# A change to a kernel

A Trainium2 kernel in raw Bass. Each change is traced through the code before it is run; then its result is given, and at the end why.

## The inputs

From the reference program:

~~~python
D_MODEL = 1024
BATCH = 1
SEQ = 2048
DEPTH = 1
DEC_BATCH = 8
DEC_SEQ = 8
PAST_LEN = 2048
PAGE_SIZE = 128
HEAD_DIM = 64
N_HEADS = D_MODEL // HEAD_DIM
N_HEADS_A = N_HEADS // 2
N_HEADS_B = N_HEADS - N_HEADS_A
D_A = N_HEADS_A * HEAD_DIM
D_B = N_HEADS_B * HEAD_DIM
N_IN = 3 * D_A + 3 * D_B + N_HEADS_A
_SPLITS = (D_A, 2 * D_A, 3 * D_A, 3 * D_A + D_B, 3 * D_A + 2 * D_B, 3 * D_A + 3 * D_B)
ROPE_DIM = HEAD_DIM // 4
ROPE_THETA = 500000.0
D_FF = 4 * D_MODEL
DILATED_PAIRS = ((128, 1), (512, 4), (2048, 16))
WIN_MAX = 2048
MAX_DIL = 16
Q_BLOCK = 128
RMS_EPS = 1e-6
NEG_INF = -1e30
FORGET_BIAS = 8.0
kernel_name = 'hybrid_fox_dilated_decoder_step'
_drawn_inputs = setup_inputs
def setup_inputs(seed: int = 0) -> dict:
    key = jax.random.key(seed)
    ks = jax.random.split(key, 20)
    n_pages = PAST_LEN // PAGE_SIZE
    n_used = DEC_BATCH * n_pages
    n_pool = n_used + n_used // 4
    wb = min(WIN_MAX, PAST_LEN)
    nrm = jax.random.normal
    f32 = jnp.float32
    return {
        'x_prompt': nrm(ks[0], (BATCH, SEQ, D_MODEL), f32),
        'x_sample': nrm(ks[1], (DEC_BATCH, DEC_SEQ, D_MODEL), f32),
        'cache_k': nrm(ks[2], (DEPTH, n_pool, PAGE_SIZE, N_HEADS_A, HEAD_DIM), f32),
        'cache_v': nrm(ks[3], (DEPTH, n_pool, PAGE_SIZE, N_HEADS_A, HEAD_DIM), f32),
        'cache_logf': jax.nn.log_sigmoid(FORGET_BIAS + 0.5 * nrm(ks[4], (DEPTH, n_pool, PAGE_SIZE, N_HEADS_A), f32)),
        'state_win_k': nrm(ks[5], (DEPTH, DEC_BATCH, wb, N_HEADS_B, HEAD_DIM), f32),
        'state_win_v': nrm(ks[6], (DEPTH, DEC_BATCH, wb, N_HEADS_B, HEAD_DIM), f32),
        'page_table': jax.random.permutation(ks[7], n_pool)[:n_used].reshape(DEC_BATCH, n_pages).astype(jnp.int32),
        'g_attn': 1.0 + 0.02 * nrm(ks[8], (DEPTH, D_MODEL), f32),
        'w_in': nrm(ks[9], (DEPTH, D_MODEL, N_IN), f32) * D_MODEL ** -0.5,
        'b_f': FORGET_BIAS + 0.1 * nrm(ks[10], (DEPTH, N_HEADS_A), f32),
        'g_qa': 1.0 + 0.02 * nrm(ks[11], (DEPTH, HEAD_DIM), f32),
        'g_ka': 1.0 + 0.02 * nrm(ks[12], (DEPTH, HEAD_DIM), f32),
        'g_qb': 1.0 + 0.02 * nrm(ks[13], (DEPTH, HEAD_DIM), f32),
        'g_kb': 1.0 + 0.02 * nrm(ks[14], (DEPTH, HEAD_DIM), f32),
        'w_o': nrm(ks[15], (DEPTH, D_MODEL, D_MODEL), f32) * D_MODEL ** -0.5,
        'g_mlp': 1.0 + 0.02 * nrm(ks[16], (DEPTH, D_MODEL), f32),
        'w_up': nrm(ks[17], (DEPTH, D_MODEL, D_FF), f32) * D_MODEL ** -0.5,
        'w_down': nrm(ks[18], (DEPTH, D_FF, D_MODEL), f32) * D_FF ** -0.5,
    }
def setup_inputs(seed=0):
    import zlib
    import numpy as np
    out = dict(_drawn_inputs(seed))
    spreads = {}
    factors = {'cache_logf': 8.0,
     'g_attn': 2.923,
     'g_qa': 8.0,
     'g_ka': 3.126,
     'g_qb': 8.0,
     'g_kb': 2.927,
     'g_mlp': 3.181}
    for name, (base, spread) in spreads.items():
        noise = np.random.default_rng([zlib.crc32(name.encode()), seed]).standard_normal(out[name].shape)
        drawn = base * np.exp(spread * noise) if base else spread * noise
        out[name] = __import__('jax').numpy.asarray(drawn.astype(out[name].dtype))
    for name, factor in factors.items():
        out[name] = (out[name] * factor).astype(out[name].dtype)
    return out
~~~

## The kernel

This version passes the check below. Parts that the changes do not touch are left out, as marked.

~~~python
from contextlib import ExitStack
import numpy as np
import concourse.bass as bass
from concourse import mybir
F32 = mybir.dt.float32
F32R = mybir.dt.float32r
BF16 = mybir.dt.bfloat16
I32 = mybir.dt.int32
ALU = mybir.AluOpType
ACT = mybir.ActivationFunctionType
AX_X = mybir.AxisListType.X
ds = bass.ds
P = 128
D_MODEL = 1024
# ... lines 15 to 21 left out
D_G = HEADS * HD
# ... lines 23 to 25 left out
N_TILES = TILES + 1
ROWS = N_TILES * P
N_SAMPLE = DEC_BATCH * DEC_SEQ
N_FA = HEADS
# ... lines 30 to 32 left out
class Phase:
# ... lines 34 to 47 left out
    def sem(self, name):
        self.held.append(self.nc.alloc_semaphore(f"{self.name}_{name}"))
# ... lines 50 to 70 left out
PASS_COLS = 2 * D_G
W_COLS = PASS_COLS + N_FA
def project(nc, c, dram):
    w_in = dram["w_in"]
    pieces = [[(0, 2 * D_G, D_G), (D_G, 5 * D_G, D_G + N_FA)],
              [(0, 0, PASS_COLS)],
              [(0, 3 * D_G, PASS_COLS)]]
    dests = [(dram["v_a"], dram["v_b"]), (dram["q_a"], dram["k_a"]), (dram["q_b"], dram["k_b"])]
    PAIRS = TILES // 2
    width = [W_COLS, PASS_COLS, PASS_COLS]
    with Phase(nc, "proj") as ph:
        w_in_slot = ph.sb("w_raw", [P, 2, W_COLS])
        w_hi = ph.sb("w_hi", [P, 2, KC * W_COLS], F32R)
        w_lo = ph.sb("w_lo", [P, 2, KC * W_COLS], F32R)
        x_in = ph.sb("x_in", [P, 2, D_MODEL])
        xg = ph.sb("xg", [P, D_MODEL])
        x_hi = ph.sb("x_hi", [P, 2, D_MODEL], F32R)
        x_lo = ph.sb("x_lo", [P, 2, D_MODEL], F32R)
        z = ph.sb("z", [P, 2, PASS_COLS])
        sq = ph.sb("sq", [P, W_COLS])
        junk = ph.sb("junk", [P, W_COLS])
        zt_more = ph.sb("zt", [P, 2, PASS_COLS])
        zt_hi = [junk[:, 0:PASS_COLS], zt_more[:, 0, :]]
        zt_lo = [xg[:, :], zt_more[:, 1, :]]
        w_raw = [w_in_slot[:, 0, :], w_in_slot[:, 1, :], sq[:, :], junk[:, :]]
        W_SLOTS = len(w_raw)
        gains = ph.sb("gains", [P, 2, 2, HD])
        g_attn = ph.sb("g_attn", [P, KC])
        b_f = ph.sb("b_f", [P, N_FA])
        rope = ph.sb("rope", [P, 2, N_TILES, 16])
        turn = ph.sb("turn", [P, 2, 16, 16])
        sums = ph.sb("sums", [P, N_TILES])
        mean = ph.sb("mean", [P, N_TILES])
        rstd = ph.sb("rstd", [P, N_TILES])
        head_sum = ph.sb("head_sum", [P, 16])
        head_mean = ph.sb("head_mean", [P, 16])
        head_rstd = ph.sb("head_rstd", [P, 16])
        minus_half = ph.sb("minus_half", [P, 16])
        fa = ph.sb("fa", [P, N_TILES * N_FA])
        lf_t = ph.sb("lf_t", [P, 5, N_TILES * N_FA])
        t_ps = [ph.ps(f"t{j}", [P, D_MODEL]) for j in range(2)]
        z_ps = [ph.ps(f"z{j}", [P, PASS_COLS]) for j in range(2)]
        consts = ph.sem("consts")
        pool_set = ph.sem("pool_set")
        w_loaded = ph.sems("w_loaded", 4)
        w_hi_done = ph.sem("w_hi_done")
        w_split = ph.sem("w_split")
        x_loaded = ph.sems("x_loaded")
        x_turned = ph.sem("x_turned")
        squared = ph.sem("squared")
        mean_done = ph.sem("mean_done")
        rstd_done = ph.sem("rstd_done")
        xg_done = ph.sem("xg_done")
        hi_done = ph.sem("hi_done")
        lo_done = ph.sem("lo_done")
        xt_kept = ph.sems("xt_kept")
        xt_loaded = ph.sems("xt_loaded")
        product = ph.sem("product")
        z_out = ph.sem("z_out")
        fa_out = ph.sem("fa_out")
        sq_z = ph.sem("sq_z")
        hsum = ph.sem("hsum")
        hmean = ph.sem("hmean")
        hrstd = ph.sem("hrstd")
        z_normed = ph.sem("z_normed")
        z_gained = ph.sem("z_gained")
        turned = ph.sem("turned")
        z_final = ph.sem("z_final")
        z_sent = ph.sems("z_sent")
        zt_turned = ph.sem("zt_turned")
        zt_hi_done = ph.sem("zt_hi_done")
        zt_lo_done = ph.sem("zt_lo_done")
        zt_sent = ph.sems("zt_sent")
        lf = ph.sem("lf")
        lf_exp = ph.sem("lf_exp")
        lf_sent = ph.sem("lf_sent")
        before_done = ph.sem("before_done")
        c_summed = ph.sem("c_summed")
        c_out = ph.sem("c_out")
# ... lines 150 to 155 stand in the diff
        def xt_use(p, i, j):
            return (N_TILES * (p - 1) + j) // 2 + i
        def zt_at(p, i, j):
            r = TILES * (p - 1) + 2 * i + j
            return r, r % 2, r // 2
        def w_slot(p, k):
            return k % W_SLOTS if p == 0 else 0
        def w_arrived(eng, p, k):
            if p == 0:
                eng.wait_ge(w_loaded[k % W_SLOTS], 16 * 2 * (k // W_SLOTS + 1))
            else:
                eng.wait_ge(w_loaded[0], 16 * (2 * KC // W_SLOTS + KC * (p - 1) + 1 + k))
        def w_part(w, p, k):
            return w[:, p % 2, ds(k * W_COLS, width[p])]
        @block.sync
        def _(sp):
            def load_w(p, k):
                for d0, s0, n in pieces[p]:
                    sp.dma_start(w_raw[w_slot(p, k)][:, d0:d0 + n], w_in[ds(k * P, P), s0:s0 + n])\
                        .then_inc(w_loaded[w_slot(p, k)], 16)
            def load_x(t, i, j):
                n, slot, _use = at(0, i, j)
                sp.wait_ge(x_turned, n + 1)
                sp.wait_ge(squared, n + 1)
                sp.dma_start(x_in[:, slot, :], dram["x"][ds(t * P, P), :]).then_inc(x_loaded[slot], 16)
            def keep_xt(i, j):
                n, slot, _use = at(0, i, j)
                sp.wait_ge(hi_done, n + 1)
                sp.wait_ge(lo_done, n + 2)
                rows = ds((2 * i + j) * P, P)
                sp.dma_start(dram["xt"][0, rows, :], x_hi[:, slot, :].bitcast(F32)).then_inc(xt_kept[slot], 16)
                sp.dma_start(dram["xt"][1, rows, :], x_lo[:, slot, :].bitcast(F32)).then_inc(xt_kept[slot], 16)
            def load_xt(p, i, j):
                n, slot, _use = at(p, i, j)
                sp.wait_ge(product, n + 1)
                rows = ds((2 * i + j) * P, P)
                sp.dma_start(x_hi[:, slot, :].bitcast(F32), dram["xt"][0, rows, :]).then_inc(xt_loaded[slot], 16)
                sp.dma_start(x_lo[:, slot, :].bitcast(F32), dram["xt"][1, rows, :]).then_inc(xt_loaded[slot], 16)
            def store_z(p, i, j):
                n, slot, _use = at(p, i, j)
                if p == 0:
                    sp.wait_ge(z_out, 4 + 2 * (n + 1))
                else:
                    sp.wait_ge(z_final, n - N_TILES + 1)
                for q in range(2):
                    sp.dma_start(dests[p][q][ds((2 * i + j) * P, P), :],
                                 z[:, slot, q * D_G:(q + 1) * D_G]).then_inc(z_sent[slot], 16)
            def store_zt(p, i, j):
                r, slot, _use = zt_at(p, i, j)
                sp.wait_ge(zt_lo_done, r + 3)
                cols = ds((2 * i + j) * P, P)
                for half, tile in ((0, zt_hi), (1, zt_lo)):
                    sp.dma_start(dram["zt"][half, p - 1, :, cols].rearrange("(b p) t -> p b t", p=P),
                                 tile[slot].rearrange("p (b t) -> p b t", t=P)).then_inc(zt_sent[slot], 16)
            sp.sem_inc(x_turned, 2)
            sp.sem_inc(squared, 2)
            for slot in range(2):
                sp.sem_inc(z_sent[slot], 32)
                sp.sem_inc(zt_sent[slot], 32)
            load_x(0, 0, 0)
            load_x(1, 0, 1)
            for k in range(W_SLOTS):
                load_w(0, k)
            sp.dma_start(g_attn[:, :], dram["g_attn"]).then_inc(consts, 16)
            sp.dma_start(b_f[:, :], dram["b_f"].partition_broadcast(P)).then_inc(consts, 16)
            for n, name in enumerate(("g_qa", "g_ka", "g_qb", "g_kb")):
                sp.dma_start(gains[:, n // 2, n % 2, :],
                             dram[name].partition_broadcast(P)).then_inc(consts, 16)
            for n, name in enumerate(("rope_cos", "rope_sin")):
                sp.dma_start(rope[:, n, :, :],
# ... lines 226 to 244 left out
            sp.wait_ge(xt_kept[1], 32 * PAIRS)
            load_xt(1, 0, 0)
            store_z(0, PAIRS - 1, 1)
            load_xt(1, 0, 1)
            store_z(0, PAIRS, 0)
            sp.wait_ge(lf, LF_STEPS)
            sp.dma_start(dram["logf"].rearrange("(t p) h -> p t h", p=P),
                         c["logf"][:, :].rearrange("p (t h) -> p t h", h=HEADS)).then_inc(lf_sent, 16)
            for p in (1, 2):
                for j in range(2):
                    if p == 2 and j == 0:
                        store_zt(1, PAIRS - 1, 1)
                    load_xt(p, 0, j + 2)
                    store_z(p, 0, j)
                if p == 1:
                    sp.wait_ge(w_split, KC * 2)
                    load_w(2, 0)
                    sp.wait_ge(c_out, 2)
                    sp.dma_start(dram["negc"].rearrange("h (a n) -> h a n", a=2), x_in[0:HEADS, :, :])\
                        .then_inc(c_sent, 16)
                for i in range(1, PAIRS - 1):
                    for j in range(2):
                        store_zt(p, i, j - 2)
                        load_xt(p, i, j + 2)
                        store_z(p, i, j)
                    if p == 1:
                        sp.wait_ge(w_split, KC * 2 + i)
                        load_w(2, i)
                store_zt(p, PAIRS - 1, -2)
                load_xt(p, PAIRS, 0)
                store_z(p, PAIRS - 1, 0)
                if p == 1:
                    sp.wait_ge(w_split, KC * 2 + PAIRS - 1)
                    load_w(2, PAIRS - 1)
                store_zt(p, PAIRS - 1, -1)
                if p == 1:
                    load_xt(2, 0, 0)
                store_z(p, PAIRS - 1, 1)
                store_zt(p, PAIRS - 1, 0)
                if p == 1:
                    load_xt(2, 0, 1)
                store_z(p, PAIRS, 0)
            store_zt(2, PAIRS - 1, 1)
            uses = 3 * N_TILES
            sp.wait_ge(z_sent[0], 32 + 32 * ((uses + 1) // 2))
            sp.wait_ge(z_sent[1], 32 + 32 * (uses // 2))
            for slot in range(2):
                sp.wait_ge(zt_sent[slot], 32 + 32 * TILES)
            sp.wait_ge(lf_sent, 16)
            sp.wait_ge(c_sent, 16)
        @block.scalar
        def _(act):
            def hi_w(p, k):
                w_arrived(act, p, k)
                act.activation(w_part(w_hi, p, k), w_raw[w_slot(p, k)][:, 0:width[p]],
                               ACT.Copy).then_inc(w_hi_done, 1)
            def hi_x(i, j):
                n, slot, use = at(0, i, j)
                act.wait_ge(x_loaded[slot], 16 * (use + 1))
                act.wait_ge(squared, n + 2)
                act.activation(junk[:, 0:D_MODEL], x_in[:, slot, :], ACT.Square,
                               accum_out=sums[:, ds(2 * i + j, 1)]).then_inc(squared, 1)
                act.wait_ge(xg_done, 2 * (n + 1))
                act.wait_ge(product, n + 1)
                if use > 0:
                    act.wait_ge(xt_kept[slot], 32 * use)
                act.activation(x_hi[:, slot, :], xg[:, :], ACT.Copy).then_inc(hi_done, 1)
            def scale(p, i, j):
                n, slot, use = at(p, i, j)
                if p == 0:
# ... lines 315 to 323 stand in the diff
                    for q in range(2):
                        act.activation(sq[:, q * D_G:(q + 1) * D_G], z[:, slot, q * D_G:(q + 1) * D_G],
                                       ACT.Square).then_inc(sq_z, 1)
            def hi_zt(p, i, j):
                r, slot, use = zt_at(p, i, j)
                act.wait_ge(zt_turned, r + 1)
                act.wait_ge(zt_sent[slot], 32 * (use + 1))
                act.activation(zt_hi[slot].bitcast(F32R), t_ps[slot][:, :], ACT.Copy).then_inc(zt_hi_done, 1)
            act.sem_inc(z_out, 4)
            for k in range(KC):
                hi_w(0, k)
            act.wait_ge(w_split, KC)
            hi_x(0, 0)
            hi_x(0, 1)
            scale(0, 0, 0)
            hi_x(0, 2)
            scale(0, 0, 1)
            for i in range(0, PAIRS - 1):
                hi_x(i, 3)
                scale(0, i, 2)
                hi_w(1, i)
                hi_x(i, 4)
                scale(0, i, 3)
            hi_w(1, PAIRS - 1)
            scale(0, PAIRS, 0)
            act.wait_ge(lf, 2)
            act.activation(lf_t[:, 1, :], lf_t[:, 0, :], ACT.Exp).then_inc(lf_exp, 1)
            for p in (1, 2):
                if p == 2:
                    hi_zt(1, PAIRS - 1, 1)
                scale(p, 0, 0)
                scale(p, 0, 1)
                if p == 1:
                    hi_w(2, 0)
                for i in range(1, PAIRS):
                    hi_zt(p, i, -2)
                    scale(p, i, 0)
                    hi_zt(p, i, -1)
                    scale(p, i, 1)
                    if p == 1:
                        hi_w(2, i)
                hi_zt(p, PAIRS, -2)
                scale(p, PAIRS, 0)
            hi_zt(2, PAIRS - 1, 1)
        @block.gpsimd
        def _(pool):
            pool.sem_inc(lo_done, 1)
            pool.memset(minus_half[:, :], -0.5).then_inc(pool_set, 1)
            pool.wait_ge(consts, 16 * 8)
            for g in range(2):
                pool.tensor_scalar(gains[:, g, 0, :], gains[:, g, 0, :], HD ** -0.5, None,
                                   ALU.mult).then_inc(pool_set, 1)
            pool.wait_ge(pool_set, 3)
            def lo_x(i, j):
                n, slot, _use = at(0, i, j)
                pool.wait_ge(mean_done, n + 1)
                pool.tensor_tensor(rstd[:, ds(2 * i + j, 1)], mean[:, ds(2 * i + j, 1)],
                                   minus_half[:, 0:1], ALU.pow).then_inc(rstd_done, 1)
                pool.wait_ge(hi_done, n + 1)
                pool.tensor_tensor(x_lo[:, slot, :], xg[:, :], x_hi[:, slot, :].bitcast(F32),
                                   ALU.subtract).then_inc(lo_done, 1)
            def norm(p, i, j):
                n, slot, _use = at(p, i, j)
                m = n - N_TILES
                zs = z[:, slot, :]
                pool.wait_ge(z_out, 4 + 2 * (n + 1))
                pool.wait_ge(hmean, m + 1)
                pool.tensor_tensor(head_rstd[:, :], head_mean[:, :], minus_half[:, :],
                                   ALU.pow).then_inc(hrstd, 1)
                pool.wait_ge(z_normed, m + 1)
                for q in range(2):
                    part = zs[:, q * D_G:(q + 1) * D_G].rearrange("p (h d) -> p h d", d=HD)
                    last = q == 1 and p == 1
                    op = pool.tensor_tensor(part, part, gains[:, p - 1, q:q + 1, :].to_broadcast([P, HEADS, HD]),
                                            ALU.mult)
                    op.then_inc(z_final if last else z_gained, 1)
                if p == 1:
                    return
                b = m - N_TILES
                pool.wait_ge(z_gained, N_TILES + 2 * (b + 1))
                zh = zs.rearrange("p (h d) -> p h d", d=HD)
                def table(a, d0, d1):
                    return rope[:, a, ds(2 * i + j, 1), d0:d1].to_broadcast([P, 16, d1 - d0])
                pool.tensor_tensor(turn[:, 0, :, :], zh[:, :, 0:16], table(0, 0, 16), ALU.mult).then_inc(turned, 1)
                pool.tensor_tensor(turn[:, 1, :, 0:8], zh[:, :, 8:16], table(1, 0, 8), ALU.mult).then_inc(turned, 1)
                pool.tensor_tensor(turn[:, 1, :, 8:16], zh[:, :, 0:8], table(1, 8, 16), ALU.mult)\
                    .then_inc(turned, 1)
                pool.wait_ge(turned, 3 * (b + 1))
                pool.tensor_tensor(zh[:, :, 0:16], turn[:, 0, :, :], turn[:, 1, :, :], ALU.add)\
                    .then_inc(z_final, 1)
            for i in range(0, PAIRS):
                for j in range(2):
                    lo_x(i, j)
            lo_x(PAIRS, 0)
            for p in (1, 2):
                for i in range(0, PAIRS):
                    for j in range(2):
                        norm(p, i, j)
                norm(p, PAIRS, 0)
        @block.vector
        def _(dve):
            def lo_w(p, k):
                dve.wait_ge(w_hi_done, KC * p + k + 1)
                dve.tensor_tensor(w_part(w_lo, p, k), w_raw[w_slot(p, k)][:, 0:width[p]],
                                  w_part(w_hi, p, k).bitcast(F32), ALU.subtract).then_inc(w_split, 1)
            def gain_x(i, j):
                n, slot, _use = at(0, i, j)
                dve.wait_ge(x_turned, n + 3)
                dve.wait_ge(lo_done, n + 1)
                for q in range(2):
                    dve.tensor_tensor(xg[:, q * 512:(q + 1) * 512].rearrange("p (k m) -> p k m", m=P),
                                      t_ps[slot][:, q * 512:(q + 1) * 512].rearrange("p (k m) -> p k m", m=P),
                                      g_attn[:, 4 * q:4 * q + 4].unsqueeze(2).to_broadcast([P, 4, P]),
                                      ALU.mult).then_inc(xg_done, 1)
            def mean_x(i, j):
                n, _slot, _use = at(0, i, j)
                dve.wait_ge(squared, n + 3)
                dve.tensor_scalar(mean[:, ds(2 * i + j, 1)], sums[:, ds(2 * i + j, 1)], 1.0 / D_MODEL, EPS,
                                  ALU.mult, ALU.add).then_inc(mean_done, 1)
            def forget(i, j):
# ... lines 444 to 450 stand in the diff
                n, slot, _use = at(p, i, j)
                m = n - N_TILES
                dve.wait_ge(sq_z, 2 * (m + 1))
                dve.tensor_reduce(head_sum[:, :], sq[:, 0:PASS_COLS].rearrange("p (h d) -> p h d", d=HD),
                                  AX_X, ALU.add).then_inc(hsum, 1)
                dve.wait_ge(hsum, m + 2)
                dve.tensor_scalar(head_mean[:, :], head_sum[:, :], 1.0 / HD, EPS, ALU.mult, ALU.add)\
                    .then_inc(hmean, 1)
                dve.wait_ge(hrstd, m + 1)
                zh = z[:, slot, :].rearrange("p (h d) -> p h d", d=HD)
                dve.tensor_tensor(zh, zh, head_rstd[:, :].unsqueeze(2).to_broadcast([P, 16, HD]), ALU.mult)\
                    .then_inc(z_normed, 1)
            def lo_zt(p, i, j):
                r, slot, _use = zt_at(p, i, j)
                dve.wait_ge(zt_hi_done, r + 1)
                dve.tensor_tensor(zt_lo[slot].bitcast(F32R), t_ps[slot][:, :], zt_hi[slot],
                                  ALU.subtract).then_inc(zt_lo_done, 1)
            dve.sem_inc(fa_out, 2)
            dve.sem_inc(hsum, 1)
            dve.sem_inc(zt_lo_done, 2)
            for k in range(KC):
                lo_w(0, k)
            dve.wait_ge(consts, 16 * 8)
            for j in range(2):
                gain_x(0, j)
                mean_x(0, j)
            for i in range(0, PAIRS - 1):
                for j in range(2):
                    forget(i, j)
                    gain_x(i, j + 2)
                    mean_x(i, j + 2)
                lo_w(1, i)
            forget(PAIRS - 1, 0)
            gain_x(PAIRS, 0)
            mean_x(PAIRS, 0)
            forget(PAIRS - 1, 1)
            lo_w(1, PAIRS - 1)
            forget(PAIRS, 0)
            step = [0]
            def chain(op):
                op.then_inc(lf, 1)
                step[0] += 1
                dve.wait_ge(lf, step[0])
            t = [lf_t[:, a, :] for a in range(5)]
            dve.wait_ge(fa_out, 2 + N_TILES)
            chain(dve.tensor_scalar(t[2], fa[:, :], -1.0, None, ALU.mult))
            chain(dve.tensor_tensor(t[0], fa[:, :], t[2], ALU.min))
            dve.wait_ge(lf_exp, 1)
            chain(dve.tensor_scalar(t[2], t[1], 2.0, None, ALU.add))
            chain(dve.reciprocal(t[3], t[2]))
            chain(dve.tensor_tensor(t[2], t[1], t[3], ALU.mult))
            chain(dve.tensor_tensor(t[3], t[2], t[2], ALU.mult))
            chain(dve.tensor_scalar(t[4], t[3], 2.0 / 15, None, ALU.mult))
            for k in (13, 11, 9, 7, 5, 3):
                chain(dve.scalar_tensor_tensor(t[4], t[4], 2.0 / k, t[3], ALU.add, ALU.mult))
            chain(dve.scalar_tensor_tensor(t[4], t[4], 2.0, t[2], ALU.add, ALU.mult))
            chain(dve.scalar_tensor_tensor(c["logf"][:, :], fa[:, :], 0.0, t[4], ALU.min, ALU.subtract))
            assert step[0] == LF_STEPS
            before, logf = c["before"], c["logf"]
            dve.memset(before[:, 0:HEADS], 0.0).then_inc(before_done, 1)
            for t in range(1, TILES):
                dve.wait_ge(before_done, t)
                dve.tensor_tensor(before[:, t * HEADS:(t + 1) * HEADS], before[:, (t - 1) * HEADS:t * HEADS],
                                  logf[:, (t - 1) * HEADS:t * HEADS], ALU.add).then_inc(before_done, 1)
            for p in (1, 2):
                if p == 2:
                    lo_zt(1, PAIRS - 1, 1)
                heads(p, 0, 0)
                heads(p, 0, 1)
                if p == 1:
                    dve.wait_ge(c_summed, 1)
                    for j in range(2):
                        dve.tensor_scalar(x_in[0:HEADS, j, :], t_ps[j][0:HEADS, :], -1.0, None,
                                          ALU.mult).then_inc(c_out, 1)
                    lo_w(2, 0)
                for i in range(1, PAIRS):
                    lo_zt(p, i, -2)
                    heads(p, i, 0)
                    lo_zt(p, i, -1)
                    heads(p, i, 1)
                    if p == 1:
                        lo_w(2, i)
                lo_zt(p, PAIRS, -2)
                heads(p, PAIRS, 0)
            lo_zt(2, PAIRS - 1, 1)
        @block.tensor
        def _(pe):
            def turn_x(i, j):
# ... lines 539 to 544 stand in the diff
                mm.then_inc(x_turned, 1)
            def products(p, i, j, first=False, between=None):
                n, slot, _use = at(p, i, j)
                if p == 0:
                    pe.wait_ge(hi_done, n + 1)
                    pe.wait_ge(lo_done, n + 2)
# ... lines 551 to 562 stand in the diff
                    for out, w0, cols in parts:
                        ws = slice(k * W_COLS + w0, k * W_COLS + w0 + cols)
                        pe.matmul(out, x_hi[:, slot, xs], w_hi[:, p % 2, ws], start=(k == 0), stop=False)
                        pe.matmul(out, x_hi[:, slot, xs], w_lo[:, p % 2, ws], start=False, stop=False)
                        mm = pe.matmul(out, x_lo[:, slot, xs], w_hi[:, p % 2, ws], start=False,
                                       stop=(k == KC - 1))
                mm.then_inc(product, 1)
            def turn_z(p, i, j):
                n, zslot, _use = at(p, i, j)
                r, slot, _u = zt_at(p, i, j)
                pe.wait_ge(z_final, n - N_TILES + 1)
                pe.wait_ge(zt_lo_done, r + 1)
                for k in range(KC):
                    mm = pe.transpose(t_ps[slot][:, k * P:(k + 1) * P], z[:, zslot, k * P:(k + 1) * P],
                                      c["ident"][:, :])
                mm.then_inc(zt_turned, 1)
            def sum_logf():
                pe.wait_ge(fa_out, 2 + N_TILES)
                pe.wait_ge(before_done, TILES)
                for t in range(TILES):
                    out = t_ps[t // 8][0:HEADS, t % 8 * P:(t % 8 + 1) * P]
                    hs = slice(t * HEADS, (t + 1) * HEADS)
                    pe.matmul(out, c["logf"][:, hs], c["upto"][:, :], start=True, stop=False)
                    mm = pe.matmul(out, c["before"][:, hs], c["ones"][:, :], start=False, stop=True)
                mm.then_inc(c_summed, 1)
            pe.sem_inc(product, 2)
            turn_x(0, 0)
            products(0, 0, 0, first=True, between=lambda: turn_x(0, 1))
            products(0, 0, 1, between=lambda: turn_x(0, 2))
            for i in range(1, PAIRS):
                products(0, i, 0, between=lambda: turn_x(i, 1))
                products(0, i, 1, between=lambda: turn_x(i, 2))
            products(0, PAIRS, 0)
            for p in (1, 2):
                pe.wait_ge(w_split, KC * (p + 1))
                products(p, 0, 0, between=(lambda: turn_z(1, PAIRS - 1, 1)) if p == 2 else None)
                products(p, 0, 1)
                if p == 1:
                    sum_logf()
                    pe.wait_ge(c_out, 2)
                for i in range(1, PAIRS):
                    for j in range(2):
                        products(p, i, j, between=lambda: turn_z(p, i, j - 2))
                products(p, PAIRS, 0, between=lambda: turn_z(p, PAIRS, -2))
            turn_z(2, PAIRS - 1, 1)
PT_BANKS = 3
PT_SLOTS = 4
O_SLOTS = 4
MAX_SLOTS = 8
S_COLS = 2048
HEAD_GROUPS = 2 * TILES // 4
class Count:
    def __init__(self, sem, n):
        self.sem, self.n = sem, n
    def start(self, eng):
        eng.sem_inc(self.sem, 2 * self.n)
    def wait(self, eng, h, k):
        eng.wait_ge(self.sem, self.n * h + 2 * self.n + k + 1)
def last_user(used, k):
    for back in range(1, len(used) + 1):
        if used[(k - back) % len(used)] & used[k]:
            return k - back
    raise ValueError("nothing used it")
def forgetting_steps():
    steps = []
    for i in range(TILES):
        w = (i + 1) * P
        steps.append([dict(q0=i * P, d=1, k0=0, w=w, p=(i % 2) * S_COLS, v=list(range(i + 1)), o=i)])
    return steps
def dilated_units():
    units, base = [], 0
    for d in (1, 4, 16):
        nb = SEQ // d // P
        for r in range(d):
            for n in range(nb):
                at = base + r * nb + n
                q0 = n * P * d + r
                if n:
                    units.append(dict(q0=q0, d=d, k0=q0 - P * d, w=2 * P, v=[at - 1, at], o=at))
                else:
                    units.append(dict(q0=q0, d=d, k0=q0, w=P, v=[at], o=at))
# ... lines 644 to 655 left out
def attend(nc, c, dram, dilated):
# ... lines 657 to 662 left out
    for s, step in enumerate(steps):
        width = sum(u["w"] for u in step)
        first_piece.append(len(pieces))
# ... lines 666 to 668 left out
    first_piece.append(NQ)
    groups = []
    first_group, last_group = [], []
    for s, step in enumerate(steps):
        blocks = [(u, b) for u in range(len(step)) for b in range(step[u]["w"] // P)]
        first_group.append(len(groups))
        groups += [(s, blocks[k:k + 4]) for k in range(0, len(blocks), 4)]
        last_group.append(len(groups) - 1)
# ... lines 677 to 691 left out
    with Phase(nc, "dil" if dilated else "fox") as ph:
# ... lines 693 to 704 left out
        t_ps = [ph.ps(f"t{k}", [P, 4 * P]) for k in range(PT_BANKS)]
# ... lines 706 to 727 left out
            before = ph.sb("before", [P, TILES * HEADS])
# ... lines 729 to 736 left out
        def branch_views(tile, hh, cols):
            out = []
            for b, d in enumerate((1, 4, 16) if dilated else (1,)):
                nb = SEQ // d // P
                for r in range(1 if d in (1, 16) else d):
                    t0 = b * TILES + r * nb
                    n = nb if d != 16 else d
                    out.append((tile[:, hh, t0:t0 + n, 0:cols], b, d, r))
# ... lines 745 to 816 left out
        def copy_group(eng, i, hh, b):
            h = 2 * i + hh
            turned.wait(eng, h, b)
            bank = t_ps[b % PT_BANKS]
# ... lines 821 to 829 left out
            if copier[b] == 0:
                op = nc.scalar.activation(to, bank[:, 0:n], ACT.Copy)
# ... lines 832 to 951 left out
        def _(pe):
# ... lines 953 to 959 left out
            def turn_head(i, hh):
# ... lines 961 to 964 left out
                for b in range(HEAD_GROUPS):
                    bank_free(h, b)
                    src = q_in if b < HEAD_GROUPS // 2 else k_in
                    for k in range(4):
                        mm = pe.transpose(t_ps[b % PT_BANKS][:, k * P:(k + 1) * P],
# ... lines 970 to 984 left out
            def turn_group(i, hh, g):
# ... lines 986 to 990 left out
                for k, (u, blk) in enumerate(blocks):
                    p0 = steps[s][u]["p"] + blk * P
                    mm = pe.transpose(t_ps[b % PT_BANKS][:, k * P:(k + 1) * P], p_sb[:, p0:p0 + P], c["ident"][:, :])
# ... lines 994 to 1045 left out
def fox_plan():
    plan = [dict(low=[], turn=[], back=[]) for _ in range(NT_FOX)]
    def spread(pieces, first, last, ahead):
        for n, q in enumerate(pieces):
            plan[first + n * (last + 1 - first) // len(pieces)]["low"].append((ahead, q))
# ... lines 1051 to 1053 left out
    plan[35]["turn"].append((1, 0))
    plan[1]["turn"].append((0, 1))
    plan[9]["turn"].append((0, 2))
    plan[21]["turn"].append((0, 3))
    plan[1]["back"].append((-1, MACROS - 1))
    for m in range(MACROS - 1):
        plan[FOX_BASE[m + 1] + 1]["back"].append((0, m))
    return plan
def attend_fox(nc, c, dram):
# ... lines 1063 to 1066 left out
    with Phase(nc, "fox") as ph:
# ... lines 1068 to 1136 left out
        def _(sp):
            def load(h):
                hh = h % 2
                q_rows, k_rows = slice(h * HD, (h + 1) * HD), slice(D_G + h * HD, D_G + (h + 1) * HD)
# ... lines 1141 to 1205 left out
        def _(act):
            def out_copy(h, m):
# ... lines 1208 to 1210 left out
                act.activation(oT[:, n % 2, :], o_ps[n % 2][0:HD + 1, :], ACT.Copy).then_inc(o_out.sem, 1)
# ... lines 1212 to 1374 left out
def sample_attend(nc, c, dram, dilated):
# ... lines 1376 to 1388 left out
    with Phase(nc, "sdil" if dilated else "sfox") as ph:
        k_in = ph.sb("k_in", [P, 2, NT, D_G])
        v_in = ph.sb("v_in", [P, 2, NT, D_G])
# ... lines 1392 to 1395 left out
        new_in = ph.sb("new_in", [2 * DEC_SEQ, 2, D_G])
        v_new = ph.sb("v_new", [DEC_SEQ, 2, D_G])
# ... lines 1398 to 1406 left out
        t_ps = [ph.ps(f"t{k}", [P, 4 * P]) for k in range(2)]
        m_ps = ph.ps("m", [P, 512])
        o_ps = ph.ps("o", [P, D_G])
# ... lines 1410 to 1420 left out
            after = ph.sb("after", [P, P])
# ... lines 1422 to 1527 left out
        def copy_tile(eng, i, x):
# ... lines 1529 to 1534 left out
            src = t_ps[x % 2][:, :].rearrange("p (j m) -> p j m", m=P)
            if copier[x] == 0:
                nc.scalar.activation(to, src, ACT.Copy).then_inc(copied[0].sem, 1)
# ... lines 1538 to 1540 left out
        def _(act):
# ... lines 1542 to 1545 left out
            with act.Fori(0, PAIRS) as i:
# ... lines 1547 to 1554 left out
                for g in range(PG + 1):
                    p_turned.wait(act, i, g)
                    pv.wait(act, i, g - 2 if g >= 2 else g - PG - 1)
                    if g < PG:
                        n = len(p_groups[g]) * P
                        op = act.activation(pT[:, g % 2, 0:n], t_ps[g % 2][:, 0:n], ACT.Copy)
                    else:
                        op = act.activation(pT_new[:, :], t_ps[g % 2][0:DEC_SEQ, 0:P], ACT.Copy)
                    op.then_inc(p_copied.sem, 1)
                out.wait(act, i, 3)
                for s2 in range(2):
                    rows = ds(i * 2 * DEC_SEQ + SEQ + s2 * DEC_SEQ, DEC_SEQ)
                    col = D_G if dilated else 0
                    act.dma_start(dram["att"][rows, col:col + D_G].rearrange("q (h d) -> h q d", h=HEADS),
# ... lines 1569 to 1571 left out
        def _(dve):
# ... lines 1573 to 1576 left out
            if not dilated:
                for k in range(2):
                    dve.wait_ge(lf_turned, k + 1)
                    dve.tensor_copy(lf_in[:, 4 * k:4 * k + 4, :, :],
                                    t_ps[k][:, :].rearrange("p (h b t) -> p h b t", h=4, b=DEC_BATCH))\
# ... lines 1582 to 1649 left out
        def _(pe):
# ... lines 1651 to 1654 left out
            if not dilated:
                pe.wait_ge(lf_loaded, 16)
                for k in range(2):
                    for h in range(4):
                        mm = pe.transpose(t_ps[k][:, h * P:(h + 1) * P], lf_pages[:, :, 4 * k + h], c["ident"][:, :])
# ... lines 1660 to 1663 left out
            def turn_tile(i, x):
# ... lines 1665 to 1672 left out
                for j in range(4):
                    mm = pe.transpose(t_ps[x % 2][:, j * P:(j + 1) * P], k_in[:, s2, t, j * P:(j + 1) * P],
# ... lines 1675 to 1689 left out
            with pe.Fori(0, PAIRS) as i:
# ... lines 1691 to 1726 left out
                def turn_p(g):
# ... lines 1728 to 1733 left out
                    if g < PG:
                        for k, t in enumerate(p_groups[g]):
                            mm = pe.transpose(t_ps[g % 2][:, k * P:(k + 1) * P], p_sb[:, t * P:(t + 1) * P],
                                              c["ident"][:, :])
                    else:
                        mm = pe.transpose(t_ps[g % 2][0:DEC_SEQ, 0:P], p_sb[:, W:W + DEC_SEQ], c["ident"][:, :])
# ... lines 1740 to 1761 left out
def join_heads(nc, c, dram, g, first, tiles, h_hi, h_lo, x1):
    with Phase(nc, f"join{g}") as ph:
# ... lines 1764 to 1766 left out
        parts = ph.sb("parts", [P, 3, HEADS, HD + 2])
# ... lines 1768 to 1771 left out
        w_raw = [(h, hg)[k // 2][:, k % 2 * D_G:(k % 2 + 1) * D_G] for k in range(4)]
# ... lines 1773 to 1824 left out
        def _(sp):
            def load_o(t, slot):
# ... lines 1827 to 1834 left out
                sp.dma_start(o_in[:, slot, 0:D_G], dram["att"][rows, 0:D_G]).then_inc(o_loaded[slot], 16)
                if not (isinstance(t, int) and t == 0):
                    sp.wait_ge(merged, 2 * t)
                sp.dma_start(parts[:, :, :, :].rearrange("p b h d -> p b (h d)"),
                             dram["dil"][:, rows, :].rearrange("b p n -> p b n")).then_inc(parts_loaded, 16)
            def load_w(k):
                sp.dma_start(w_raw[k % 4], dram["w_o"][k // 2 * P:(k // 2 + 1) * P,
                                                             k % 2 * D_G:(k % 2 + 1) * D_G])\
# ... lines 1843 to 1861 left out
        def _(act):
# ... lines 1863 to 1865 left out
            def hi_o(t):
                act.wait_ge(o_turned, t + 1)
                for q in range(2):
                    if not (isinstance(t, int) and t == 0):
                        act.wait_ge(product, 2 * t + q - 1)
                    half = slice(q * D_G, (q + 1) * D_G)
                    act.activation(o_hi[:, half], to_ps[:, half], ACT.Copy).then_inc(o_hi_done, 1)
            def hi_h(t):
                act.wait_ge(hg_done, 2 * (t + 1))
                act.activation(h_hi[:, :, ds(t * P, P)] if not isinstance(t, int) or t < n_prompt else
# ... lines 1876 to 1878 left out
                               ACT.Copy).then_inc(h_hi_done, 1)
            def body(t, odd=None):
# ... lines 1881 to 1891 left out
                act.activation(h[:, :], x1[:, ds(t, 1), :].rearrange("p a n -> p (a n)"), ACT.Copy,
                               scale=stat[:, 2:3]).then_inc(h_done, 1)
# ... lines 1894 to 1896 left out
            for k in range(2 * KC):
# ... lines 1898 to 1900 left out
                act.activation(w_hi[:, k // 2, k % 2 * D_G:(k % 2 + 1) * D_G], w_raw[k % 4], ACT.Copy).then_inc(w_hi_done, 1)
# ... lines 1902 to 1905 left out
        def _(pool):
            pool.memset(minus_half[:, :], -0.5).then_inc(half_set, 1)
            pool.wait_ge(half_set, 1)
            def weigh(t):
                pool.wait_ge(weights, 7 * (t + 1))
                pool.tensor_tensor(parts[:, :, :, 0:HD], parts[:, :, :, 0:HD],
# ... lines 1912 to 1930 left out
        def _(dve):
            m = parts[:, :, :, HD + 1]
            l = parts[:, :, :, HD]
# ... lines 1934 to 1949 left out
            def branch_sum(t, slot, uses):
                dve.wait_ge(weighed, t + 1)
                dve.wait_ge(o_loaded[slot], 16 * uses)
                out = o_in[:, slot, D_G:D_MODEL].rearrange("p (h d) -> p h d", d=HD)
                dve.tensor_tensor(out, parts[:, 0, :, 0:HD], parts[:, 1, :, 0:HD], ALU.add).then_inc(merged, 1)
                dve.wait_ge(merged, 2 * t + 1)
                dve.tensor_tensor(out, out, parts[:, 2, :, 0:HD], ALU.add).then_inc(merged, 1)
            def lo_o(t):
                for q in range(2):
                    dve.wait_ge(o_hi_done, 2 * t + q + 1)
                    half = slice(q * D_G, (q + 1) * D_G)
# ... lines 1961 to 1971 left out
            def body(t, odd=None, uses=None):
# ... lines 1973 to 1980 left out
                for q in range(2):
                    part = x1[:, ds(t, 1), q * D_G:(q + 1) * D_G].rearrange("p a n -> p (a n)")
                    dve.tensor_tensor(part, pr_ps[slot][:, q * D_G:(q + 1) * D_G], part, ALU.add).then_inc(added, 1)
# ... lines 1984 to 1991 left out
            for k in range(2 * KC):
# ... lines 1993 to 1996 left out
                half = slice(k % 2 * D_G, (k % 2 + 1) * D_G)
# ... lines 1998 to 2012 left out
        def _(pe):
# ... lines 2014 to 2031 left out
            def body(t, odd=None):
                has, prompt = ahead(t)
                slot = t % 2 if isinstance(t, int) else odd
                for half in range(2):
# ... lines 2036 to 2040 left out
                    for k in range(half * KC // 2, (half + 1) * KC // 2):
                        a = slice(k * P, (k + 1) * P)
                        for q in range(2):
                            b = slice(q * D_G, (q + 1) * D_G)
# ... lines 2045 to 2056 left out
def mlp(nc, c, dram, g, first, tiles, h_hi, h_lo, x1):
# ... lines 2058 to 2065 left out
    with Phase(nc, f"mlp{g}") as ph:
# ... lines 2067 to 2123 left out
        def _(act):
            def hi_w(b, par):
                for q in range(PIECES):
                    act.wait_ge(w_loaded[q % 2], 16 * (2 * b + q // 2 + 1))
                    act.activation(w_hi[:, par, q, :], w_raw[:, q % 2, :], ACT.Copy).then_inc(w_hi_done, 1)
            def relu(s, par, ch):
# ... lines 2130 to 2137 left out
                act.activation(u_hi[:, u_slot(par, ch), :, 0:n], u[:, :, 0:n], ACT.Copy).then_inc(u_hi_done, 1)
            def body(b, par, more):
                for ch in range(NCH):
                    if ch == 0 and more:
                        act.wait_ge(y_done, tiles_before(b))
                        hi_w(b + 1, 1 - par)
# ... lines 2144 to 2158 left out
            hi_w(0, 0)
            relu(0, 0, 0)
            cur[0] = 0
            def first_body():
                hi_w(1, 1)
# ... lines 2164 to 2189 left out
        def _(dve):
# ... lines 2191 to 2201 left out
            def body(b, par, more):
                for ch, (t0, nt, _c0, n) in enumerate(chunks):
                    if ch == 0 and more:
                        lo_w(b + 1, 1 - par)
                    for m in range(nt):
# ... lines 2207 to 2212 left out
                        for q in range(2):
                            part = x1[0:rows, t, q * D_G:(q + 1) * D_G]
                            dve.tensor_tensor(part, y_ps[(tiles * par + t) % 2][0:rows, q * D_G:(q + 1) * D_G], part,
# ... lines 2216 to 2220 left out
        def _(pe):
# ... lines 2222 to 2235 left out
            def down(b, par, ch, first_tiles):
# ... lines 2237 to 2239 left out
                for m in range(nt):
# ... lines 2241 to 2245 left out
                    for q in range(2):
                        out = out_ps[0:rows, q * D_G:(q + 1) * D_G]
                        b_ = slice(q * D_G, (q + 1) * D_G)
# ... lines 2249 to 2330 left out
def layout(inputs):
    a = {k: np.asarray(v) for k, v in inputs.items()}
    out = {
# ... lines 2334 to 2337 left out
        "cache_k": a["cache_k"][0].reshape(-1, PAGE, D_G),
        "cache_v": a["cache_v"][0].reshape(-1, PAGE, D_G),
        "cache_logf": a["cache_logf"][0],
        "win_k": a["state_win_k"][0].reshape(DEC_BATCH, PAST, D_G),
        "win_v": a["state_win_v"][0].reshape(DEC_BATCH, PAST, D_G),
# ... lines 2343 to 2348 left out
OUTS = {
    "y": (ROWS, D_MODEL),
    "k_a": (ROWS, D_G), "v_a": (ROWS, D_G), "logf": (ROWS, HEADS), "k_b": (ROWS, D_G), "v_b": (ROWS, D_G),
    "new_win_k": (DEC_BATCH, PAST, D_G), "new_win_v": (DEC_BATCH, PAST, D_G),
}
SCRATCH = {"xt": (2, ROWS, D_MODEL), "zt": (2, 2, PASS_COLS, SEQ), "negc": (HEADS, SEQ),
           "q_a": (ROWS, D_G), "q_b": (ROWS, D_G), "att": (ROWS, D_MODEL),
# ... lines 2356 to 2382 left out
~~~

## The check

Each version is built for the chip and then run in the instruction-level simulator with its race detector on. The run must end, and the outputs must be finite and agree with the reference within bounds. A version can fail by a data race, a semaphore race, a deadlock, NaN or inf, wrong values, a read of memory that it has not written, or a refusal by the build. The simulator fills memory that was never written with NaN and refuses most reads of bytes that still belong to an earlier tile.

## Change 1, to the kernel above

~~~diff
--- before.py
+++ after.py
@@ -150,6 +150,7 @@
         c_sent = ph.sem("c_sent")
         block = ph.block()
         LF_STEPS = 15
+        THIRD = W_COLS // 3
         def at(p, i, j):
             n = N_TILES * p + 2 * i + j
             return n, n % 2, n // 2
@@ -315,9 +316,17 @@
                     act.wait_ge(rstd_done, n + 1)
                 act.wait_ge(product, n + 3)
                 act.wait_ge(z_sent[slot], 32 * (use + 1))
-                for q in range(2):
-                    act.activation(z[:, slot, q * D_G:(q + 1) * D_G], z_ps[slot][:, q * D_G:(q + 1) * D_G],
-                                   ACT.Copy, scale=rstd[:, ds(2 * i + j, 1)]).then_inc(z_out, 1)
+                by = rstd[:, ds(2 * i + j, 1)]
+                if p == 0:
+                    both = z_ps[slot][:, :].rearrange("p (b n) -> p b n", b=2)[:, :, 0:THIRD]
+                    act.activation(z[:, slot, 0:2 * THIRD].rearrange("p (b n) -> p b n", b=2), both,
+                                   ACT.Copy, scale=by).then_inc(z_out, 1)
+                    act.activation(z[:, slot, 2 * THIRD:PASS_COLS], t_ps[slot][:, 0:PASS_COLS - 2 * THIRD],
+                                   ACT.Copy, scale=by).then_inc(z_out, 1)
+                else:
+                    for q in range(2):
+                        act.activation(z[:, slot, q * D_G:(q + 1) * D_G], z_ps[slot][:, q * D_G:(q + 1) * D_G],
+                                       ACT.Copy, scale=by).then_inc(z_out, 1)
                 if p > 0:
                     act.wait_ge(z_out, 4 + 2 * (n + 1))
                     act.wait_ge(hsum, n - N_TILES + 1)
@@ -444,7 +453,7 @@
                 n, slot, _use = at(0, i, j)
                 dve.wait_ge(rstd_done, n + 1)
                 dve.wait_ge(product, n + 3)
-                dve.scalar_tensor_tensor(fa[:, ds((2 * i + j) * N_FA, N_FA)], t_ps[slot][:, 0:N_FA],
+                dve.scalar_tensor_tensor(fa[:, ds((2 * i + j) * N_FA, N_FA)], t_ps[slot][:, THIRD - N_FA:THIRD],
                                          rstd[:, ds(2 * i + j, 1)], b_f[:, :], ALU.mult, ALU.add)\
                     .then_inc(fa_out, 1)
             def heads(p, i, j):
@@ -539,6 +548,7 @@
                 n, slot, use = at(0, i, j)
                 pe.wait_ge(x_loaded[slot], 16 * (use + 1))
                 pe.wait_ge(fa_out, n + 1)
+                pe.wait_ge(z_out, 2 * (n + 1))
                 for k in range(KC):
                     mm = pe.transpose(t_ps[slot][:, k * P:(k + 1) * P], x_in[:, slot, k * P:(k + 1) * P],
                                       c["ident"][:, :])
@@ -551,12 +561,14 @@
                 else:
                     pe.wait_ge(xt_loaded[slot], 32 * (xt_use(p, i, j) + 1))
                 pe.wait_ge(z_out, 2 * (n + 1))
-                parts = [(z_ps[slot][:, q * D_G:(q + 1) * D_G], q * D_G, D_G) for q in range(2)]
                 if p == 0:
-                    parts.append((t_ps[slot][:, 0:N_FA], PASS_COLS, N_FA))
+                    parts = [(z_ps[slot][:, 0:THIRD], 0, THIRD), (z_ps[slot][:, D_G:D_G + THIRD], THIRD, THIRD),
+                             (t_ps[slot][:, 0:THIRD], 2 * THIRD, THIRD)]
+                else:
+                    parts = [(z_ps[slot][:, q * D_G:(q + 1) * D_G], q * D_G, D_G) for q in range(2)]
                 for k in range(KC):
                     xs = slice(k * P, (k + 1) * P)
-                    if k == 2 and between:
+                    if k == 3 and between:
                         between()
                     if first:
                         pe.wait_ge(w_split, KC * p + k + 1)
~~~

### Trace

1. The hunks in order.
- Hunk 1 adds `THIRD = W_COLS // 3`. With HEADS = 8, HD = 64: D_G = 512, PASS_COLS = 1024, W_COLS = 1032, THIRD = 344.
- Hunk 2, `scale` on ScalarE for p == 0: one copy from the first 344 columns of each bank of `z_ps[slot]` into `z[:, slot, 0:688]`, one copy from `t_ps[slot][:, 0:336]` into `z[:, slot, 688:1024]`. Two increments of `z_out`.
- Hunk 3, `forget` on VectorE: reads `t_ps[slot][:, 336:344]` in place of `[:, 0:8]`.
- Hunk 4, `turn_x` on TensorE: adds `pe.wait_ge(z_out, 2 * (n + 1))`.
- Hunk 5, `products`: three outputs of 344 columns for p == 0; `between()` moves from k == 2 to k == 3.

2. Shapes and banks. `z_ps[slot]` and `t_ps[slot]` are [128, 1024] fp32, 4 KiB per partition, two banks each; four such tiles fill all 8 banks. The outputs `z_ps[:, 0:344]`, `z_ps[:, 512:856]` and `t_ps[:, 0:344]` each lie inside one bank and each is at most 512 columns. Each bank holds one accumulation group, opened by `start=(k == 0)`, so no group clears another's bits. 3 × 344 = 1032 = `width[0]`, and `ws` for k = 7 ends at 7 × 1032 + 688 + 344 = 8256 = KC × W_COLS. In bounds.

3. Column mapping. Weight columns 0..343 go to `z_ps` columns 0..343, 344..687 to `z_ps` columns 512..855, 688..1031 to `t_ps` columns 0..343. The view `both` splits 1024 into b = 2, n = 512 and keeps 0:344, giving [128, 2, 344]; the destination `z[:, slot, 0:688]` splits into [128, 2, 344]. The second copy maps `t_ps` 0..335 to z columns 688..1023, weight columns 688..1023. The forget gate is weight columns 1024..1031, which is `t_ps` 336..343, and `forget` reads `THIRD - N_FA:THIRD` = 336:344. Every byte read was written by the matmuls of the same tile. ScalarE may read PSUM, the writes go to SBUF, and the later dim of `both` steps 512 elements within the row. Values are right.

4. The count of `z_out`. It starts at 4 and gains 2 per `scale` in both branches, so after tile n it is 4 + 2(n + 1), the figure `store_z` and `norm` wait for. The value 2(n + 1) = 4 + 2(n − 1) means tile n − 2 has been copied out.

5. Does `turn_x(n)` overwrite `t_ps[slot]` before ScalarE has read tile n − 2's third part? The new wait `z_out >= 2 * (n + 1)` closes it: n = 0 needs 2, n = 1 needs 4 (both met at start), n = 2 needs 6 (scale of tile 0 complete), n = 16 needs 34 (tile 14). `fa_out >= n + 1` covers VectorE's read in the same way, starting from 2.

6. Can that wait deadlock? `turn_x(n)` is issued inside `products(n − 1)`, after `products(n − 2)` has incremented `product`. ScalarE order is hi_x(0), hi_x(1), scale(0), hi_x(2), scale(1), hi_x(3), scale(2). `scale(n − 2)` stands behind `hi_x(n − 1)`, which needs `turn_x(n − 1)` and `gain_x(n − 1)`, both earlier, and which `products(n − 1)` already waited on through `hi_done`. `scale(n − 2)` needs `product >= n + 1`, `rstd_done` of tile n − 2 and `z_sent` of tile n − 4. None depends on `turn_x(n)`. The pass-0 order of stores on the sync queue is in left-out lines 226 to 244. No cycle in the printed lines.

7. The move of `between` to k == 3. KC = 8, so k = 3 is reached. For the first tile `turn_x(0, 1)` now follows the waits `w_split >= 1..3`; VectorE runs all eight `lo_w(0, k)` before any `gain_x`, and ScalarE all `hi_w(0, k)` before `hi_x`, so these do not hang on it. The transposes target the other slot's `t_ps`, so the open group in `t_ps[slot]` keeps its bits. For p > 0 `turn_z` keeps its waits on `z_final` and `zt_lo_done`.

8. Does `products(n)` write `t_ps[slot][:, 0:344]` while `gain_x(n)` still reads the transposed x? `products` waits `hi_done >= n + 1`; `hi_x` waited `xg_done >= 2(n + 1)`, both halves of `gain_x(n)`. Ordered, for the wider output as well.

9. First writers of `t_ps` after pass 0. `sum_logf` writes `t_ps[0]` and `t_ps[1]` rows 0..7 after `products(1, 0, 1)`, n = 18, which waits `z_out >= 38`. Scale of tile 16 brings `z_out` to 4 + 34 = 38. So ScalarE's last new read of `t_ps[0]` (tile 16) and of `t_ps[1]` (tile 15) is complete before those writes.

10. Two readers of one bank. After the change `t_ps[slot]` bank 0 (columns 0..511) is read by ScalarE in `scale(0, n)`, columns 0..335, and by VectorE in `forget(n)`, columns 336..343, both on all 128 partitions, so all four quadrants. Is either ordered after the other?
- `scale` for p == 0 waits `rstd_done >= n + 1`, `product >= n + 3`, `z_sent[slot] >= 32(use + 1)`.
- `forget` waits `rstd_done >= n + 1` and `product >= n + 3`.
- Tile 0: both wait `rstd_done >= 1` and `product >= 3`; `z_sent[0]` is already 32. ScalarE stands at scale(0) after hi_x(1); VectorE stands at forget(0) after mean_x(1). The last matmul of `products(0)` releases both.
- An indirect order? Instructions ahead of scale(n) on ScalarE end with hi_x(n + 1), which waits on `gain_x(n + 1)`; VectorE issues `gain_x(n + 1)` before `forget(n)`, so nothing of `forget(n)` is seen. Ahead of `forget(n)` VectorE waited `squared` of tile n + 1, which ScalarE issues before scale(n). `scale` never waits on `fa_out`, `forget` never on `z_out`.
- Tile 7 and tile 16 have the same waits: `product >= 10` and `product >= 19` on both engines.
The Trainium skill, PSUM — Partial Sum Buffer, states that any two engines on one bank and quadrant at once raise a collision error, a ScalarE read against a VectorE read included, and also at disjoint columns. Before the change ScalarE did not touch `t_ps` in pass 0. The pair is unordered on every tile.

11. Weighing. Shapes, mapping, counts and the write-after-read on `t_ps` all close, the last by the new `z_out` wait. One fault stands: the unordered ScalarE and VectorE reads of `t_ps[slot]` bank 0, first met at tile 0 when `product` reaches 3. The missing order holds on every schedule. The bytes are disjoint and both accesses are reads, so a detector that went by address alone would let it through; the check names PSUM bank conflicts among its races. The forecast is a data race of that kind.

Verdict before the run: it fails with a data race (chance of passing: 22 in 100).

### Result

The version failed with a data race.

~~~text
PsumBankConflict: PSUM bank conflict (core 0): Activation READ(proj_t0) and the earlier DVE READ(proj_t0) both use PSUM bank 0, partitions 0-31, and nothing orders them: the earlier instruction is DVE instruction #16 and engine Activation is only synchronized with DVE instructions through #14.
Prior Instruction I-1679 : DVE TensorScalarPtr wait:S[proj_product]>=3 out=[dt.float32@proj_fa_set:[[136, 128], [1, 8]]] in=[dt.float32@proj_t0_set+336:[[1024, 128], [1, 8]], dt.float32@proj_rstd_set:[[17, 128], [1, 1]], dt.float32@proj_b_f_set:[[8, 128], [1, 8]]] op0=AluOpType.mult reverse0=False op1=AluOpType.add reverse1=False apply_transpose=False is_tensor_scalar_addr=False is_scalar_tensor_tensor=True is_tensor_tensor_scan=False negate_second_output=False  update:S[proj_fa_out]++1
Current Instruction I-673 : ACT Activation out=[dt.float32@proj_z_set+688:[[2048, 128], [1, 336]]] in=[dt.float32@proj_t0_set:[[1024, 128], [1, 336]], 0, dt.float32@proj_rstd_set:[[17, 128], [1, 1]], 0] func=ActivationFunctionType.Copy  update:S[proj_z_out]++1
~~~

## Trying a fix

Step 10 found it: `forget(0)`, released by `proj_product` >= 3, and the second copy of `scale` both read bank 0 of `proj_t0` unordered. One must wait. `forget` can: `scale` waiting on `fa_out` would deadlock through `lo_w(1, i)` and the later `hi_w(1, i)`.

~~~diff
--- before.py
+++ after.py
@@ -454,4 +454,5 @@
                 dve.wait_ge(rstd_done, n + 1)
                 dve.wait_ge(product, n + 3)
+                dve.wait_ge(z_out, 4 + 2 * (n + 1))
                 dve.scalar_tensor_tensor(fa[:, ds((2 * i + j) * N_FA, N_FA)], t_ps[slot][:, THIRD - N_FA:THIRD],
                                          rstd[:, ds(2 * i + j, 1)], b_f[:, :], ALU.mult, ALU.add)\
~~~

`z_out` reaches 4 + 2(n + 1) only when both copies of tile n are complete, so VectorE reads after ScalarE on every tile. Later increments come from ScalarE in order. The risk is a cycle, but `gain_x(n + 2)`, behind `forget(n)`, already needed that count through `turn_x`, and `lo_w(1, 7)` needs `hi_w(1, 7)`, which follows `scale` of tile 15. A fault hidden so far, or one in the left-out stores, remains possible. Chance of passing: 88 in 100.

The patched version passed the check.

The run confirms that the new wait in `forget` orders it after both copies of `scale` without a deadlock; the patched version was not run on a chip. The patch cures the fault. On tiles 2, 4, ..., 14 the wait adds nothing, since `lo_w(1, i)` already put `forget` after `scale`. On the other tiles it is what orders the two reads. No other printed place needs it.

## Why change 1 failed

The deciding rule is in the Trainium skill, PSUM — Partial Sum Buffer: two engines may not access one bank and quadrant at once, read against read and disjoint columns included. Before the change `forget` was safe because `scale` read only `z_ps`. By that page a chip would raise the collision error when the reads overlap in time, with status 1004 and possibly wrong data (not run).

The trace in hindsight. Step 10 decided it. The result settles step 11's doubt: for two engines' accesses to PSUM the detector goes by bank and quadrant, not by address alone.

Two steps hold a false statement. Step 10 says "The pair is unordered on every tile": on tiles 2, 4, ..., 14 ScalarE issues `hi_w(1, i)` after `scale(0, i, 2)`, and VectorE waits for that `hi_w(1, i)` in `lo_w(1, i)` before `forget(i + 1, 0)`, so there `forget` comes after `scale`. The pair is unordered on tile 0, on the odd tiles and on tile 16, where `hi_w(1, PAIRS - 1)`, not a `hi_x`, stands directly ahead of `scale`. Step 11 says "the check names PSUM bank conflicts among its races": the check as printed names data races and semaphore races only.

Step 6 rested on the left-out pass-0 store order, and the pass of the patched version shows no deadlock there. KC = 8, TILES = 16 and HEADS = 8 were inferred, and the message's strides 136 and 17 fit the values of TILES and HEADS.

To carry over. When a change gives a PSUM tile a new ScalarE or VectorE reader or writer, list every other engine that touches the same bank and quadrant and find the wait, or the chain of waits, that orders the pair; waiting on the same producer does not order two readers, even at disjoint columns.
